# A change to a kernel

A Trainium2 kernel in raw Bass. Each change is traced through the code before it is run; then its result is given, and at the end why.

## The inputs

From the reference program:

~~~python
D_MODEL = 1024
BATCH = 1
SEQ = 1024
DEPTH = 2
DEC_BATCH = 8
DEC_SEQ = 4
PAST_LEN = 4096
PAGE_SIZE = 128
D_HEAD = 64
H_SB = 8
H_DSA = 8
KV_DSA = 2
H_IDX = 8
D_IDX = 64
DSA_TOPK = 256
Q_BLOCK = 128
ROPE_THETA = 10000.0
RK_N = 64
RK_H = D_MODEL // RK_N
RK_DECAY_LORA = 64
RK_AAA_LORA = 64
RK_GATE_LORA = 160
RK_GN_EPS = 64e-5
D_FF = 2816
CONV_W = 3
NORM_EPS = 1e-6
N_ATT_LAYERS = (DEPTH + 1) // 2
N_RWKV_LAYERS = DEPTH // 2
ATT_WIDTH = (H_SB + H_DSA) * D_HEAD
SPLIT_SIZES = (H_SB * D_HEAD, H_SB * D_HEAD, H_SB * D_HEAD,
               H_DSA * D_HEAD, KV_DSA * D_HEAD, KV_DSA * D_HEAD,
               H_IDX * D_IDX, D_IDX, H_IDX)
SPLIT_POINTS = [int(s) for s in np.cumsum(SPLIT_SIZES)[:-1]]
ATT_IN = int(sum(SPLIT_SIZES))
kernel_name = 'sb_dsa_rwkv7_convffn_step'
~~~

The reference program's inputs, by name, type and shape:

~~~text
x_prompt: float32 [1, 1024, 1024]
x_sample: float32 [8, 4, 1024]
cache_sb_k: float32 [1, 320, 128, 8, 64]
cache_sb_v: float32 [1, 320, 128, 8, 64]
cache_dsa_k: float32 [1, 320, 128, 2, 64]
cache_dsa_v: float32 [1, 320, 128, 2, 64]
cache_idx_k: float32 [1, 320, 128, 64]
page_table: int32 [8, 32]
state_wkv: float32 [1, 8, 16, 64, 64]
state_shift: float32 [1, 8, 1024]
state_ffn_conv: float32 [2, 8, 2, 5632]
norm_mix_pre: float32 [2, 1024]
norm_mix_post: float32 [2, 1024]
norm_ffn_pre: float32 [2, 1024]
norm_ffn_post: float32 [2, 1024]
att_w_in: float32 [1, 1024, 2888]
att_w_out: float32 [1, 1024, 1024]
rk_mix: float32 [1, 6, 1024]
rk_w_r: float32 [1, 1024, 1024]
rk_w_k: float32 [1, 1024, 1024]
rk_w_v: float32 [1, 1024, 1024]
rk_w_o: float32 [1, 1024, 1024]
rk_w0: float32 [1, 1024]
rk_w1: float32 [1, 1024, 64]
rk_w2: float32 [1, 64, 1024]
rk_a0: float32 [1, 1024]
rk_a1: float32 [1, 1024, 64]
rk_a2: float32 [1, 64, 1024]
rk_g1: float32 [1, 1024, 160]
rk_g2: float32 [1, 160, 1024]
rk_k_k: float32 [1, 1024]
rk_k_a: float32 [1, 1024]
rk_r_k: float32 [1, 16, 64]
rk_ln_w: float32 [1, 1024]
rk_ln_b: float32 [1, 1024]
ffn_w_up: float32 [2, 1024, 5632]
ffn_conv_w: float32 [2, 3, 5632]
ffn_conv_b: float32 [2, 5632]
ffn_w_down: float32 [2, 2816, 1024]
~~~

## The kernel

This version passes the check below. Parts that the changes do not touch are left out, as marked.

~~~python
from contextlib import ExitStack
import concourse.bass as bass
from concourse import mybir
F32 = mybir.dt.float32
BF16 = mybir.dt.bfloat16
I32 = mybir.dt.int32
ACT = mybir.ActivationFunctionType
ALU = mybir.AluOpType
AX = mybir.AxisListType
P = 128
D = 1024
KD = D // P
SEQ = 1024
NT = SEQ // P
NB, NQ = 8, 4
NS = NB * NQ
T = SEQ + NS
NCH = 3
CW = T // NCH
# ... lines 20 to 22 left out
DH = 64
HP = 4
D_FF = 2816
KF = D_FF // P
EPS = 1e-6
FILL = -1e30
TOPK = 256
LOW = -3e38
OFF_KA, OFF_VA, OFF_QB, OFF_KB, OFF_VB, OFF_QI, OFF_KI, OFF_WI = 512, 1024, 1536, 2048, 2176, 2304, 2816, 2880
class Link:
    def __init__(self, eng, sem):
        self.eng, self.sem, self.base, self.n, self.start = eng, sem, 0, 0, 0
    def __call__(self, ins):
        ins.then_inc(self.sem, 1)
        self.n += 1
        self.eng.wait_ge(self.sem, self.base + self.n)
    def enter(self, i, per):
        self.start = self.base + self.n
        self.base, self.n = i * per + self.start, 0
    def leave(self, times, per):
        assert self.n == per, (self.n, per)
        self.base, self.n = self.start + times * per, 0
class Stage:
    def __init__(self, nc, name):
        self.nc, self.name, self.sems = nc, name, []
# ... lines 48 to 50 left out
    def sb(self, name, shape, dt=F32):
        return self.ctx.enter_context(self.nc.sbuf_tensor(f"{self.name}_{name}", shape, dt))
    def ps(self, name, shape, dt=F32):
        return self.ctx.enter_context(self.nc.psum_tensor(f"{self.name}_{name}", shape, dt))
    def sem(self, name):
        s = self.nc.alloc_semaphore(f"{self.name}_{name}")
        self.sems.append(s)
        return s
# ... lines 59 to 102 left out
        raw = [s.ps(f"raw{i}", [P, KD, P]) for i in range(2)]
        even = [s.ps(f"even{i}", [P, KD, P]) for i in range(2)]
        loaded = [s.sem(f"loaded{t}") for t in range(NT + 1)]
        (gained, tabled, followed, squared, rooted, inverted, normed, turned, even_turned, copied, even_copied) = (s.sem(x) for x in (
            "gained", "tabled", "followed", "squared", "rooted", "inverted", "normed", "turned", "even_turned", "copied", "even_copied"))
# ... lines 108 to 206 left out
def stage_project(nc, K, name, rounds, hT, A, w, done_too=None, junk=None):
    with Stage(nc, name) as s:
        cos, sin, half = K.tables
        acc = [s.ps(f"acc{u}", [P, NCH, 512]) for u in range(2)]
        w_loaded = [s.sem(f"w_loaded{u}") for u in range(2)]
        product, taken, steps = s.sem("product"), s.sem("taken"), s.sem("steps")
# ... lines 213 to 339 left out
    at = sum((t + 1) * P for t in CHOOSING if t < qt)
# ... lines 341 to 344 left out
        kept = [free[:, i * SEQ:(i + 1) * SEQ] for i in range(3)]
        prod = [s.ps(f"prod{i}", [P, 1024]) for i in range(3)]
        product, relued, weighed, turned, laid, followed = (s.sem(x) for x in ("product", "relued", "weighed", "turned", "laid", "followed"))
# ... lines 348 to 408 left out
        self.done = 0
# ... lines 410 to 416 left out
        at = sum((qt + 1) * P for qt in CHOOSING[:t])
# ... lines 418 to 432 left out
        first = 3 + self.n
# ... lines 434 to 436 left out
        bit, at = 30 - (r - first) // self.PER, (r - first) % self.PER
# ... lines 438 to 456 left out
def stage_stick_prompt(nc, K, A, oT):
    steps = [(i, qc, lt) for i in range(HP) for qc in range(2) for lt in range(qc * 4 + 3, -1, -1)]
    M = len(steps)
    R = 3
    first = [m for m in range(M) if steps[m][2] == steps[m][1] * 4 + 3]
# ... lines 462 to 473 left out
        (z_ready, exp_r, capped, ln_r, sp_ready, masked, added, summed, w_ready, w_masked, w_used, o_taken, zeroed) = (s.sem(x) for x in (
            "z_ready", "exp", "capped", "ln", "sp_ready", "masked", "added", "summed", "w_ready", "w_masked", "w_used", "o_taken", "zeroed"))
# ... lines 476 to 621 left out
        (product, masked_r, negated, expd, inverted, scaled, p_turned, p_taken_a, p_taken_v, o_ready, o_taken, laid) = (s.sem(x) for x in (
            "product", "masked", "negated", "expd", "inverted", "scaled", "p_turned", "p_taken_a", "p_taken_v", "o_ready", "o_taken", "laid"))
# ... lines 624 to 634 left out
            def multiply(u):
                qt, p = units[u]
                if u >= 2:
                    pe.wait_ge(masked_r, u - 1)
                h = order(p)
                r, g = h % 4, h // 4
                rows = slice(g * DH, g * DH + DH)
                for a in range(0, width(qt), 512):
                    b = min(a + 512, width(qt))
                    last = pe.matmul(prod[u % 2][:, a:b], A.qb[rows, r, qt * P:(qt + 1) * P], A.kb[rows, 0, a:b], start=True, stop=True)
                last.then_inc(product, 1)
# ... lines 646 to 786 left out
    steps = []
    for half in range(2):
# ... lines 789 to 1057 left out
def stage_index_sample(nc, K, A, I, own):
# ... lines 1059 to 1061 left out
    CH = G * PAGE
    HK = CH // 2
# ... lines 1064 to 1069 left out
        ring = s.sb("ring", [P, NR, G, DH])
# ... lines 1071 to 1078 left out
        acc = [s.ps(f"acc{i}", [P, 512]) for i in range(2)]
        misc = acc[1]
        (built, laid, small, small_taken, steps, turned, copied, product, relued, chunk_done, chunk_taken) = (
            s.sem(x) for x in ("built", "laid", "small", "small_taken", "steps", "turned", "copied", "product",
                               "relued", "chunk_done", "chunk_taken"))
# ... lines 1084 to 1243 left out
def stage_sparse_sample(nc, K, A, I, O, oT):
# ... lines 1245 to 1247 left out
    CH = G * PAGE
# ... lines 1249 to 1254 left out
    with Stage(nc, "ssparse") as s:
# ... lines 1256 to 1266 left out
        acc = [s.ps(f"acc{i}", [P, 512]) for i in range(2)]
# ... lines 1268 to 1314 left out
        def _(pe):
# ... lines 1316 to 1331 left out
            def logits(g):
# ... lines 1333 to 1340 left out
                pe.matmul(acc[g % 2][:, :], bias_rows(half), bias[:, c * CH:(c + 1) * CH], start=False, stop=True,
                          skip_group_check=True).then_inc(x_prod, 1)
# ... lines 1343 to 1361 left out
            def values(half, c):
# ... lines 1363 to 1366 left out
                for u in range(G if c < NC else 1):
                    for b4 in range(4):
                        dst = o[b4 * NS:(b4 + 1) * NS, 0:P]
                        at = u * P + b4 * NS
                        if c == NC:
                            if b4 == 0:
                                pe.wait_ge(new_v, 16)
                            last = pe.matmul(dst, turned_w[0:NQ, n % 2, at:at + NS], vnew[:, half * 4 + b4, :], start=False, stop=True,
                                             skip_group_check=True)
# ... lines 1376 to 1382 left out
                        last = pe.matmul(dst, turned_w[:, n % 2, at:at + NS], vring(v % VR)[:, u, :], start=(c == 0 and u == 0), stop=False,
                                         skip_group_check=True)
# ... lines 1385 to 1456 left out
        def _(dve):
            link = Link(dve, steps)
# ... lines 1459 to 1519 left out
class Lead:
# ... lines 1521 to 1530 left out
            self.mixed = s.sem("mixed")
    def store(self, act):
        if self.keep:
            src, dram, dram_new = self.keep
# ... lines 1535 to 1561 left out
def stage_linear(nc, K, name, src, kt, loads, n, dst, lead=None, first=None, follow=None):
    per = min(n, 2)
    with Stage(nc, name) as s:
        w = [first if u == 0 and first is not None else s.sb(f"w{u}", [P, kt, P]) for u in range(per)]
        acc = [s.ps(f"acc{u}", [P, NCH, 512]) for u in range(per)]
        w_loaded = [s.sem(f"w_loaded{u}") for u in range(per)]
        product, taken, followed = s.sem("product"), s.sem("taken"), s.sem("followed")
# ... lines 1569 to 1573 left out
        def _(sp):
# ... lines 1575 to 1585 left out
            if follow:
# ... lines 1587 to 1589 left out
                sp.wait_ge(followed, 16 * len(follow))
# ... lines 1591 to 1595 left out
        def _(pe):
            lead.turn(pe, K)
            with pe.Fori(0, n // per) as i:
                for u in range(per):
                    pe.wait_ge(w_loaded[u], 16 * n_loads * (i + 1))
# ... lines 1601 to 1607 left out
                    last.then_inc(product, 1)
        @block.vector
        def _(dve):
            dve.sem_inc(taken, per)
            lead.mix(dve)
            lead.copy(dve)
            with dve.Fori(0, n // per) as i:
                for u in range(per):
                    dve.wait_ge(product, per * i + u + 1)
                    out = dst[:, bass.ds(per * i + u, 1), :].rearrange("p o (c n) -> p (o c) n", c=NCH)
                    dve.tensor_copy(out, chunks(acc[u])).then_inc(taken, 1)
def column_loads(w, kt):
    W = w.rearrange("(k p) n -> p k n", p=P)
    return lambda i: [(W[:, :, bass.ds(i * P, P)], slice(0, P), slice(0, kt))]
def attention_out_loads(w):
    W = w[0:HP * P].rearrange("(k p) n -> p k n", p=P)
    S = w[HP * P:].rearrange("(g r d) n -> g d r n", g=2, r=HP)
# ... lines 1625 to 1627 left out
class Taps:
    def __init__(self, conv_w, conv_b, state, taps, stateT):
        self.conv_w, self.conv_b, self.state, self.taps, self.stateT = conv_w, conv_b, state, taps, stateT
# ... lines 1631 to 1638 left out
    def turn(self, pe, K, acc):
        M = 2 * KF
# ... lines 1641 to 1646 left out
    def take(self, dve, acc):
        dve.wait_ge(self.turned, 1)
        dve.tensor_copy(self.taps[:, :, :].rearrange("p j m -> p (j m)"), acc[:, 2, 0:8 * KF])
        dve.tensor_copy(self.stateT.rearrange("p (u m) n -> p u (m n)", u=2), acc[:, 0:2, 0:KF * 16]).then_inc(self.taken, 1)
class Ends:
    def __init__(self, last_u, out_p, out_s, dst):
        self.last_u, self.out_p, self.out_s = last_u, out_p, out_s
        self.rows = dst[:, 2:KD, :].rearrange("p k t -> p (k t)")
    def allocate(self, s):
        self.turned, self.taken, self.stored = s.sem("ends_turned"), s.sem("ends_taken"), s.sem("ends_stored")
    def turn(self, pe, K, acc):
        for g in range(2 * KF // 4):
            if g >= NCH:
                pe.wait_ge(self.taken, g - NCH + 1)
            for m in range(4):
                last = pe.transpose(acc[0:18, g % NCH, m * P:(m + 1) * P], self.last_u[:, g * 4 + m, :], K.ident[:, :])
            last.then_inc(self.turned, 1)
    def take(self, dve, acc):
        for g in range(2 * KF // 4):
            dve.wait_ge(self.turned, g + 1)
            dve.tensor_copy(self.rows[0:18, g * 512:(g + 1) * 512], acc[0:18, g % NCH, :]).then_inc(self.taken, 1)
    def store(self, act):
# ... lines 1669 to 1675 stand in the diff
        inverse = [s.sb(f"inverse{i}", [P, CW]) for i in range(2)]
        gcol = s.sb("gcol", [P, KD])
        acc = [s.ps(f"acc{u}", [P, NCH, 512]) for u in range(2)]
        power = [s.ps(f"power{i}", [P, 512]) for i in range(2)]
        w_loaded = [s.sem(f"w_loaded{u}") for u in range(2)]
        (product, taken, squared, summed, gained, fetched, rooted, inverted, spread, scaled, added, spread_taken, followed) = (s.sem(x) for x in (
            "product", "taken", "squared", "summed", "gained", "fetched", "rooted", "inverted", "spread", "scaled", "added", "spread_taken",
            "followed"))
        n_loads = len(loads(0))
        for part in (taps, ends):
            if part:
                part.allocate(s)
        block = s.block()
        @block.sync
        def _(sp):
            if first is not None:
                sp.sem_inc(w_loaded[0], 16 * n_loads)
            for n in range(KD):
                if n > 0 or first is None:
                    if n >= 2:
                        sp.wait_ge(product, n - 1)
                    for dram, rows, ks in loads(n):
                        sp.dma_start(w[n % 2][rows, ks, :], dram).then_inc(w_loaded[n % 2], 16)
                if n == 1:
                    with nc.allow_non_contiguous_dma(reason="8 KiB of gains, one per partition"):
# ... lines 1701 to 1716 stand in the diff
                pe.matmul(bank[:, :], K.zeros16[:, 0:P], K.zeros16[:, :], start=True, stop=False, skip_group_check=True)
            def sums(i, n):
                pe.wait_ge(squared, KD * i + n + 1)
                for c in range(NCH):
                    last = pe.matmul(power[i][32 * c:32 * c + 32, 0:CW], K.ones[:, 0:32], square[:, n % 2, c * CW:(c + 1) * CW], start=False,
                                     stop=(n == KD - 1), skip_group_check=True)
                last.then_inc(summed, 1)
            def spread_rows(i):
                pe.wait_ge(inverted, i + 1)
                for c in range(NCH):
                    last = pe.matmul(acc[i][:, c, 0:CW], K.ones[32 * c:32 * c + 1, :], inverse[i][32 * c:32 * c + 1, :], start=True, stop=True)
                last.then_inc(spread, 1)
            for n in range(KD):
                pe.wait_ge(w_loaded[n % 2], 16 * n_loads * (n // 2 + 1))
                if n == 1 and ends:
                    ends.turn(pe, K, acc[1])
                    pe.wait_ge(ends.taken, 2 * KF // 4)
                if n >= 2:
                    pe.wait_ge(taken, n - 1)
                for c in range(NCH):
                    for k in range(kt):
                        last = pe.matmul(acc[n % 2][:, c, 0:CW], w[n % 2][:, k, :], src[:, k, c * CW:(c + 1) * CW],
                                         start=(k == 0), stop=(k == kt - 1))
                last.then_inc(product, 1)
                if n >= 1:
                    sums(0, n - 1)
            sums(0, KD - 1)
            pe.wait_ge(taken, KD)
            spread_rows(0)
            if taps:
                taps.turn(pe, K, acc[1])
            if gain_next is not None:
                for k in range(KD):
                    sums(1, k)
                if taps:
                    pe.wait_ge(taps.taken, 1)
                spread_rows(1)
        @block.scalar
        def _(act):
# ... lines 1756 to 1763 left out
            act.activation(inverse[0][0:96, :], power[0][0:96, 0:CW], ACT.Sqrt, bias=K.eps[0:96, 0:1], scale=1.0 / D).then_inc(rooted, 1)
            if gain_next is not None:
                for k in range(KD):
                    act.wait_ge(added, k + 1)
                    act.wait_ge(summed, KD + k - 1)
                    act.activation(square[:, k % 2, :], x_out[:, k, :], ACT.Square).then_inc(squared, 1)
                act.wait_ge(summed, 2 * KD)
                act.activation(inverse[1][0:96, :], power[1][0:96, 0:CW], ACT.Sqrt, bias=K.eps[0:96, 0:1], scale=1.0 / D).then_inc(rooted, 1)
                act.wait_ge(spread, 2)
                act.activation(row3(K.rstd[:, :]), chunks(acc[1]), ACT.Copy).then_inc(spread_taken, 1)
        @block.vector
        def _(dve):
            if ends:
                ends.take(dve, acc[1])
            for n in range(KD):
                dve.wait_ge(product, n + 1)
                if n == 2 and ends:
                    dve.wait_ge(ends.stored, 32)
# ... lines 1782 to 1785 left out
            dve.wait_ge(gained, 16 if gain_next is None else 32)
            if fetch is not None:
                dve.wait_ge(fetched, 16)
            dve.wait_ge(spread, 1)
            def add(k):
                dve.wait_ge(scaled, k + 1)
                dve.tensor_tensor(x_out[:, k, :], x_in[:, k, :], dst[:, k, :], ALU.add).then_inc(added, 1)
            for k in range(KD):
                dve.scalar_tensor_tensor(out=row3(dst[:, k, :]), in0=row3(dst[:, k, :]), scalar=gcol[:, k:k + 1], in1=chunks(acc[0]),
                                         op0=ALU.mult, op1=ALU.mult).then_inc(scaled, 1)
                if k >= 1:
                    add(k - 1)
                if k == 4 and taps:
                    taps.take(dve, acc[1])
            add(KD - 1)
# ... lines 1801 to 1894 stand in the diff
    def __init__(self, nc, c, K, I, O, layer):
        self.nc, self.K, self.I, self.O, self.layer = nc, K, I, O, layer
        self.stack = c.enter_context(ExitStack())
        tensor = self.stack.enter_context
# ... lines 1899 to 1904 stand in the diff
    def follow(self):
        return [(self.w_up[:, :, :], up_first(self.I.ffn_w_up[self.layer]))]
    def run(self, x, h, gain_next):
        nc, K, I, O, layer = self.nc, self.K, self.I, self.O, self.layer
# ... lines 1909 to 1920 stand in the diff
        rows = s.sb("rows", [P, 2, D])
        tp = [s.ps(f"tp{i}", [P, KD, P]) for i in range(2)]
        turned, taken = s.sem("turned"), s.sem("taken")
        stored = [s.sem(f"stored{i}") for i in range(2)]
        block = s.block()
        @block.tensor
        def _(pe):
            for t in range(NT + 1):
                n = P if t < NT else NS
# ... lines 1930 to 1953 left out
CHUNK = 64
# ... lines 1955 to 1961 left out
def stage_rwkv_vectors(nc, K, I, x, h, xx, V, E, B, prev, O, follow):
    n_vec = len(VECTORS)
    with Stage(nc, "vec") as s:
# ... lines 1965 to 1967 left out
        ends = s.sb("ends", [P, KD, 1 + NB])
# ... lines 1969 to 1972 left out
        made, spread, followed, scaled, shifted = (s.sem(n) for n in ("made", "spread", "followed", "scaled", "shifted"))
        loaded, turned, taken, picked, stored = (s.sem(x) for x in ("loaded", "turned", "taken", "picked", "stored"))
        block = s.block()
        src = [I.rk_mix[0][j] for j in range(6)] + [x[0] for x in (I.rk_w0, I.rk_a0, I.rk_k_k, I.rk_k_a)]
# ... lines 1977 to 1985 left out
        def _(sp):
# ... lines 1987 to 1989 left out
            for dst_w, dram in follow:
                sp.dma_start(dst_w, dram).then_inc(followed, 16)
# ... lines 1992 to 1995 left out
            sp.dma_start(O.shift_p[0], last_row[0:1, :]).then_inc(stored, 16)
            sp.dma_start(O.shift_s[0], last_row[1:1 + NB, :]).then_inc(stored, 16)
            sp.wait_ge(stored, 32)
            sp.wait_ge(spread, 16 * (NCH - 1))
# ... lines 2000 to 2041 left out
def stage_lora(nc, K, name, m, w1, second, rank, inner, bias, outer, dst, lead, follow=()):
    parts = [(a, min(P, rank - a)) for a in range(0, rank, P)]
    with Stage(nc, name) as s:
        w2 = s.sb("w2", [P, len(parts), D])
        t = [K.rstd if i == 0 else s.sb(f"t{i}", [P, T]) for i in range(len(parts))]
        acc = [s.ps(f"acc{i}", [P, NCH, 512]) for i in range(2)]
        loaded, product, taken, followed = s.sem("loaded"), s.sem("product"), s.sem("taken"), s.sem("followed")
# ... lines 2049 to 2098 left out
def sums_of_heads(pe, E, bank, k, src):
    for c in range(NCH):
        last = pe.matmul(bank[32 * c:32 * c + 16, 0:CW], E[:, k, :], src[:, c * CW:(c + 1) * CW], start=False, stop=(k == KD - 1),
                         skip_group_check=True)
# ... lines 2103 to 2105 left out
        last = pe.matmul(bank3[:, c, 0:CW], B[32 * c:32 * c + 16, k, :], rows[32 * c:32 * c + 16, :], start=True, stop=True)
    return last
def stage_keys(nc, K, V, E, B, k_, a_, kk, bb, kf, S):
    VK, VA = VECTORS.index("k_k"), VECTORS.index("k_a")
    with Stage(nc, "keys") as s:
# ... lines 2111 to 2115 left out
        (squared, summed, rooted, steps, kf_half, kk_made, bb_made, spread_made, turned, row_taken, stored_row) = (s.sem(x) for x in (
            "squared", "summed", "rooted", "steps", "kf_half", "kk_made", "bb_made", "spread_made", "turned", "row_taken",
            "stored_row"))
# ... lines 2119 to 2172 left out
        def _(dve):
            link = Link(dve, steps)
# ... lines 2175 to 2198 left out
def stage_recurrence(nc, K, I, S, O, yrow, y, scratch):
    H = 16
    C2 = 2 * CHUNK
    with Stage(nc, "scan") as s:
        rate, bb, kf, v, L, minus = (s.sb(x, [P, KD, P]) for x in ("rate", "bb", "kf", "v", "L", "exp_minus"))
        AR = s.sb("AR", [P, 3, KD, P])
# ... lines 2205 to 2218 left out
        U = s.ps("u", [P, 8, 512])
        names = ("r", "rate", "kk", "bb", "kf", "v")
        QR = DH // 4
        new = {n: spare[:, 4 * D + i * NQ * DH:4 * D + (i + 1) * NQ * DH].rearrange("p (q j) -> p q j", q=NQ) for i, n in enumerate(names)}
# ... lines 2223 to 2632 left out
        def _(dve):
# ... lines 2634 to 2662 left out
            def take_big(t, q):
# ... lines 2664 to 2667 left out
                for a in range(2):
                    bank = U[:, 4 + q % 2 * 2 + a, :].rearrange("p (k j x n) -> p k j x n", k=2, j=2, x=2)
# ... lines 2670 to 2693 left out
            def take_transitions(t):
                for n in range(2):
                    dve.wait_ge(g_made, 2 * t + n + 1)
                    ks = slice(4 * n, 4 * n + 4)
                    for c in range(2):
                        bank = U[:, 6 - 2 * n + c, :].rearrange("p (k x n) -> p k x n", k=4, x=2)
# ... lines 2700 to 2745 left out
            done = 0
            for t in range(NT + 1):
# ... lines 2748 to 2752 left out
                done = some(done, sample_share(t, 0))
                for l in range(1, NLV):
# ... lines 2755 to 2770 left out
                    done = some(done, sample_share(t, l))
# ... lines 2772 to 2774 left out
def stage_rwkv_out(nc, K, S, V, E, B, yrow, r, kf, y, follow):
    VR, VW, VB = (VECTORS.index(x) for x in ("r_k", "ln_w", "ln_b"))
    with Stage(nc, "gn") as s:
# ... lines 2778 to 2782 left out
        rstd, bonus = s.sb("rstd", [P, CW]), s.sb("bonus", [P, CW])
# ... lines 2784 to 2848 left out
        def _(act):
# ... lines 2850 to 2859 left out
            act.activation(bonus[0:96, :], dot[0:96, 0:CW], ACT.Copy).then_inc(bonus_taken, 1)
        @block.vector
        def _(dve):
# ... lines 2863 to 2866 left out
            dve.tensor_copy(y[:, :, SEQ:T], mid[1][:, 0, 0:KD * NS].rearrange("p (k n) -> p k n", k=KD)).then_inc(row_taken, 1)
# ... lines 2868 to 2873 left out
            dve.reciprocal(rstd[0:96, :], rstd[0:96, :]).then_inc(inverted, 1)
            def scale(k):
                dve.wait_ge(rstd_spread, k + 1)
                dve.wait_ge(moved, KD)
                dve.scalar_tensor_tensor(out=row3(y[:, k, :]), in0=row3(y[:, k, :]), scalar=V[:, VW, k:k + 1], in1=chunks(mid[0]),
                                         op0=ALU.mult, op1=ALU.mult).then_inc(scaled, 1)
# ... lines 2880 to 2884 left out
            def shift(k):
                dve.wait_ge(scaled, k + 1)
                dve.wait_ge(weighed, k + 1)
                dve.scalar_tensor_tensor(out=y[:, k, :], in0=y[:, k, :], scalar=V[:, VB, k:k + 1], in1=v[:, k, :],
                                         op0=ALU.add, op1=ALU.add).then_inc(shifted, 1)
            def gate(k):
# ... lines 2891 to 2899 left out
def rwkv(nc, K, I, O, x, h, F):
    S = Names()
    S.r, S.rate, S.kk, S.bb, S.kf, S.v, S.g, S.x = (
        nc.dram_tensor(f"s_{n}", (P, KD, T), F32).ap() for n in ("r", "rate", "kk", "bb", "kf", "v", "g", "x"))
    S.new = {n: nc.dram_tensor(f"s_{n}_new", (NS, D), F32).ap() for n in ("r", "rate", "kk", "bb", "kf", "v")}
    yrow = nc.dram_tensor("s_y_new", (NS, D), F32).ap()
    with ExitStack() as outer:
# ... lines 2907 to 2909 left out
        with ExitStack() as c:
# ... lines 2911 to 2913 left out
            def first(w):
# ... lines 2915 to 2919 left out
            m, z = (c.enter_context(nc.sbuf_tensor(n, [P, KD, T], F32)) for n in ("mixed", "projected"))
# ... lines 2921 to 2928 left out
            stage_lora(nc, K, "lg", m, lg1, I.rk_g2[0], 160, ACT.Sigmoid, None, ACT.Copy, x,
                       lead(5, (z, S.rate, S.new["rate"]), idle))
            stage_lora(nc, K, "la", m, la1, I.rk_a2[0], 64, ACT.Copy, V[:, VECTORS.index("a0"), :], ACT.Sigmoid, z,
                       lead(4, (x, S.g, None)), first(I.rk_w_k[0]))
            stage_linear(nc, K, "rk", m, KD, column_loads(I.rk_w_k[0], KD), KD, xx, lead(2), w0)
            stage_keys(nc, K, V, E, B, xx, z, h, m, x, S)
        stage_recurrence(nc, K, I, S, O, yrow, h, x)
        with ExitStack() as c:
            with ExitStack() as c2:
                r = c2.enter_context(nc.sbuf_tensor("receptance", [P, KD, T], F32))
# ... lines 2939 to 2945 stand in the diff
    ctx = ExitStack()
    def sb(c, name, shape, dt=F32):
        return c.enter_context(nc.sbuf_tensor(name, shape, dt))
    with ctx:
        K.ones, K.ident = sb(ctx, "ones", [P, P]), sb(ctx, "ident", [P, P])
        K.eps = sb(ctx, "eps", [P, 1])
        K.zeros16 = sb(ctx, "zeros16", [P, 512], BF16)
        K.x_save = nc.dram_tensor("x_save", (P, KD, T), F32).ap()
        K.saved = nc.alloc_semaphore("x_saved")
        oT = sb(ctx, "oT", [P, KD, T])
        with ExitStack() as att:
# ... lines 2957 to 2972 left out
            with ExitStack() as c:
                A.va, A.vb, A.wi = sb(c, "va", [P, HP, T]), sb(c, "vb", [P, 1, T]), sb(c, "wi", [8, T])
                with ExitStack() as c2:
                    hT = sb(c2, "hT", [P, KD, T])
                    W = I.att_w_in[0].rearrange("(k p) n -> p k n", p=P)
                    index, others = input_rounds(W, A)
                    free = oT[:, :, :].rearrange("p k t -> p (k t)")
# ... lines 2980 to 2992 left out
            K.step_keys_in = [nc.alloc_semaphore(f"step_keys_in{i}") for i in range(STEP_PAGES)]
            K.unit_keys_in = [nc.alloc_semaphore(f"unit_keys_in{i}") for i in range(UNITS_AHEAD)]
            own = A.scores[:, 0:STEP_PAGES // 2 * 512].rearrange("p (i n) -> p i n", n=512)
            stage_index_sample(nc, K, A, I, own)
            stage_stick_sample(nc, K, A, I, O, oT, own)
            stage_sparse_sample(nc, K, A, I, O, oT)
        h = sb(ctx, "h", [P, KD, T])
        K.rstd, K.gain = sb(ctx, "rstd", [P, T]), sb(ctx, "gain", [P, KD])
        x = oT
        with ExitStack() as c:
# ... lines 3003 to 3009 stand in the diff
            rwkv(nc, K, I, O, x, h, F)
            F.run(x, h, None)
        stage_y(nc, K, "y", x, O.y_prompt, O.y_sample)
NAMES = ['x_prompt', 'x_sample', 'cache_sb_k', 'cache_sb_v', 'cache_dsa_k', 'cache_dsa_v', 'cache_idx_k', 'page_table',
         'state_wkv', 'state_shift', 'state_ffn_conv', 'norm_mix_pre', 'norm_mix_post', 'norm_ffn_pre', 'norm_ffn_post',
         'att_w_in', 'att_w_out', 'rk_mix', 'rk_w_r', 'rk_w_k', 'rk_w_v', 'rk_w_o', 'rk_w0', 'rk_w1', 'rk_w2',
         'rk_a0', 'rk_a1', 'rk_a2', 'rk_g1', 'rk_g2', 'rk_k_k', 'rk_k_a', 'rk_r_k', 'rk_ln_w', 'rk_ln_b',
         'ffn_w_up', 'ffn_conv_w', 'ffn_conv_b', 'ffn_w_down']
OUTS = [('y_prompt', (1, SEQ, D)), ('y_sample', (NB, NQ, D)),
# ... lines 3019 to 3023 left out
def kernel(x_prompt, x_sample, cache_sb_k, cache_sb_v, cache_dsa_k, cache_dsa_v, cache_idx_k, page_table,
# ... lines 3025 to 3047 left out
    I, O, K = Names(), Names(), Names()
# ... lines 3049 to 3052 left out
     I.rk_r_k, I.rk_ln_w, I.rk_ln_b, I.ffn_w_up, I.ffn_conv_w, I.ffn_conv_b, I.ffn_w_down) = (aps[n] for n in NAMES)
    (O.y_prompt, O.y_sample, O.sb_k_p, O.sb_k_s, O.sb_v_p, O.sb_v_s, O.dsa_k_p, O.dsa_k_s, O.dsa_v_p,
     O.dsa_v_s, O.idx_k_p, O.idx_k_s, O.wkv_p, O.wkv_s, O.shift_p, O.shift_s, O.ffn_conv_p, O.ffn_conv_s) = (outs[n] for n, _ in OUTS)
    K.cos, K.sin = aps["rope_cos"], aps["rope_sin"]
# ... lines 3057 to 3059 left out
~~~

## The check

Each version is built for the chip and then run in the instruction-level simulator with its race detector on. The run must end, and the outputs must be finite and agree with the reference within bounds. A version can fail by a data race, a semaphore race, a deadlock, NaN or inf, wrong values, a read of memory that it has not written, or a refusal by the build. The simulator fills memory that was never written with NaN and refuses most reads of bytes that still belong to an earlier tile.

## Change 1, to the kernel above

~~~diff
--- before.py
+++ after.py
@@ -1669,7 +1669,7 @@
         act.wait_ge(self.taken, 2 * KF // 4)
         act.dma_start(self.out_p.rearrange("b w n -> (b w) n"), self.rows[0:2, 0:2 * D_FF]).then_inc(self.stored, 16)
         act.dma_start(self.out_s.rearrange("b w n -> (b w) n"), self.rows[2:18, 0:2 * D_FF]).then_inc(self.stored, 16)
-def stage_out(nc, K, name, src, kt, loads, dst, x_in, x_out, gain, gain_next, fetch=None, first=None, taps=None, ends=None, follow=()):
+def stage_out(nc, K, name, src, kt, loads, dst, x_in, x_out, gain, gain_next, fetch=None, first=None, taps=None, ends=None, follow=(), save=None):
     with Stage(nc, name) as s:
         w = [first if u == 0 and first is not None else s.sb(f"w{u}", [P, kt, P]) for u in range(2)]
         square = s.sb("square", [P, 2, T])
@@ -1701,16 +1701,20 @@
                         sp.dma_start(gcol[:, :], gain.rearrange("(k p) -> p k", p=P)).then_inc(gained, 16)
                         if gain_next is not None:
                             sp.dma_start(K.gain[:, :], gain_next.rearrange("(k p) -> p k", p=P)).then_inc(gained, 16)
-                    if fetch is not None:
-                        sp.dma_start(x_in[:, :, :], fetch).then_inc(fetched, 16)
                     if taps:
                         taps.load(sp)
+                if n == 2 and fetch is not None:
+                    sp.dma_start(x_in[:, :, :], fetch).then_inc(fetched, 16)
             if follow:
                 sp.wait_ge(product, KD - 1)
                 for dst_w, dram in follow:
                     sp.dma_start(dst_w, dram).then_inc(followed, 16)
                 sp.wait_ge(followed, 16 * len(follow))
             sp.wait_ge(gained, 16 if gain_next is None else 32)
+            if save is not None:
+                for k in range(KD):
+                    sp.wait_ge(added, k + 1)
+                    sp.dma_start(save[0][:, k, :], x_out[:, k, :]).then_inc(save[1], 16)
         @block.tensor
         def _(pe):
             for bank in power:
@@ -1801,94 +1805,233 @@
             if gain_next is not None:
                 dve.wait_ge(rooted, 2)
                 dve.reciprocal(inverse[1][0:96, :], inverse[1][0:96, :]).then_inc(inverted, 1)
-def stage_ffn_up(nc, K, name, w_up, x, hT, taps, stateT, last_u, hidden, first, follow):
+GROUPS = 4
+GP, GS = SEQ // GROUPS, NS // GROUPS
+GW = GP + GS
+HALF = 2 * GW
+HK = KD // 2
+PRODUCTS = 7
+def stage_ffn_up(nc, K, name, w_up, x, saved, hT, taps, stateT, last_u, hidden, first, follow):
     W = w_up.rearrange("(k p) n -> p k n", p=P)
     UW = 2 + SEQ + NB * 6
     CO = UW - 2
     S0 = 2 + SEQ
-    SP2 = SEQ - 2 * CW
+    PAIRS = KF // 2
     with Stage(nc, name) as s:
-        w = [first, s.sb("w1", [P, KD, P])]
+        raw = [[first if (par, u) == (0, 0) else s.sb(f"w{par}{u}", [P, KD, P]) for u in range(2)] for par in range(2)]
         ubuf = [s.sb(f"u{u}", [P, UW]) for u in range(2)]
         cbuf = [s.sb(f"c{u}", [P, UW]) for u in range(2)]
-        acc = [s.ps(f"acc{u}", [P, NCH, 512]) for u in range(2)]
-        w_loaded = [s.sem(f"w_loaded{u}") for u in range(2)]
-        product, evacuated, conved, gelued, steps, zeroed, scaled, followed = (s.sem(x) for x in (
-            "product", "evacuated", "conved", "gelued", "steps", "zeroed", "scaled", "followed"))
+        free = x[:, :, :].rearrange("p k t -> p (k t)")
+        t1, t2, t4 = (free[:, i * HK * HALF:(i + 1) * HK * HALF].rearrange("p (k n) -> p k n", k=HK) for i in range(3))
+        mixes = free[:, 3 * HK * HALF:3 * HK * HALF + 4 * HK * P].rearrange("p (i k n) -> p i k n", i=4, k=HK)
+        s1, s2, s3, s4 = (mixes[:, i] for i in range(4))
+        p1 = K.rstd[:, 0:HALF].rearrange("p (g n) -> p g n", g=2)
+        u2 = K.rstd[:, HALF:2 * HALF].rearrange("p (g n) -> p g n", g=2)
+        u3 = s.sb("u3", [P, 2, GW])
+        lower, upper = slice(0, HK), slice(HK, KD)
+        b11, t3, b21, b22 = hT[:, lower, 0:HALF], hT[:, lower, HALF:T], hT[:, upper, 0:HALF], hT[:, upper, HALF:T]
+        acc = {n: s.ps(f"acc_{n}", [P, 2, 512]) for n in "abcd"}
+        w_loaded = [[s.sem(f"w_loaded{par}{u}") for u in range(2)] for par in range(2)]
+        product, copied, first_done, evac, mixed, tmade, conved, gelued, kept, steps, zeroed, scaled, followed = (s.sem(n) for n in (
+            "product", "copied", "first_done", "evac", "mixed", "tmade", "conved", "gelued", "kept", "steps", "zeroed", "scaled", "followed"))
+        s.sems.append(saved)
         block = s.block()
-        def per_seq(ap, a, b):
+        def done(j, n):
+            return PRODUCTS * j + n + 1
+        def ev(j, n):
+            return 8 * j + n + 1
+        def seqs(ap, a, b):
             return ap.rearrange("p (b t) -> p b t", b=NB)[:, :, a:b]
+        def prompt_cols(u, half):
+            return ubuf[u][:, 2 + half * 2 * GP:2 + (half + 1) * 2 * GP].rearrange("p (g n) -> p g n", g=2)
+        def sample_cols(u, half):
+            four = ubuf[u][:, S0:UW].rearrange("p (b t) -> p b t", b=NB)[:, 4 * half:4 * half + 4, 2:6]
+            return four.rearrange("p (g b) t -> p g b t", g=2)
+        def main(t):
+            return t[:, :, 0:GP]
+        def tail(t):
+            return t[:, :, GP:GW].rearrange("p g (b t) -> p g b t", t=NQ)
+        def bank(n):
+            return acc[n][:, :, 0:GW]
         @block.sync
         def _(sp):
-            sp.sem_inc(w_loaded[0], 16)
-            sp.dma_start(w[1][:, :, :], W[:, :, D_FF:D_FF + P]).then_inc(w_loaded[1], 16)
-            with sp.Fori(0, KF - 1) as j:
-                for u in range(2):
-                    sp.wait_ge(product, 2 * j + u + 1)
-                    sp.dma_start(w[u][:, :, :], W[:, :, bass.ds(j * P + u * D_FF + P, P)]).then_inc(w_loaded[u], 16)
+            sp.sem_inc(w_loaded[0][0], 16)
+            sp.dma_start(raw[0][1][:, :, :], W[:, :, D_FF:D_FF + P]).then_inc(w_loaded[0][1], 16)
+            for u in range(2):
+                sp.dma_start(raw[1][u][:, :, :], W[:, :, u * D_FF + P:u * D_FF + 2 * P]).then_inc(w_loaded[1][u], 16)
+            with sp.Fori(0, PAIRS - 1) as i:
+                for par in range(2):
+                    j = 2 * i + par
+                    sp.wait_ge(product, done(j, 6))
+                    sp.wait_ge(mixed, 4 * j + 4)
+                    for u in range(2):
+                        sp.dma_start(raw[par][u][:, :, :], W[:, :, bass.ds(j * P + 2 * P + u * D_FF, P)]).then_inc(w_loaded[par][u], 16)
+            sp.wait_ge(product, done(KF - 1, 3))
             for dst_w, dram in follow:
                 sp.dma_start(dst_w, dram).then_inc(followed, 16)
             sp.wait_ge(followed, 16 * len(follow))
         @block.tensor
         def _(pe):
-            with pe.Fori(0, KF) as j:
-                for u in range(2):
-                    pe.wait_ge(w_loaded[u], 16 * (j + 1))
-                    pe.wait_ge(evacuated, 2 * j + u + 1)
-                    for c in range(NCH):
-                        for k in range(KD):
-                            if u == 0:
-                                pe.wait_ge(scaled, c * KD + k + 1)
-                            last = pe.matmul(acc[u][:, c, 0:CW], w[u][:, k, :], hT[:, k, c * CW:(c + 1) * CW],
-                                             start=(k == 0), stop=(k == KD - 1))
-                    last.then_inc(product, 1)
+            pe.sem_inc(product, 1)
+            def multiply(n, weights, moving, begin):
+                for g in range(2):
+                    for k in range(HK):
+                        last = pe.matmul(acc[n][:, g, 0:GW], weights[:, k, :], moving[:, k, g * GW:(g + 1) * GW], start=begin and k == 0,
+                                         stop=k == HK - 1, skip_group_check=True)
+                last.then_inc(product, 1)
+            with pe.Fori(0, PAIRS) as i:
+                for par in range(2):
+                    j = 2 * i + par
+                    gate, value = raw[par]
+                    pe.wait_ge(w_loaded[par][0], 16 * (i + 1))
+                    pe.wait_ge(first_done, j + 1)
+                    pe.wait_ge(scaled, 3 * HK)
+                    multiply("a", gate[:, lower, :], b11, True)
+                    pe.wait_ge(mixed, 4 * j + 1)
+                    pe.wait_ge(tmade, 1)
+                    pe.wait_ge(evac, ev(j, 0))
+                    multiply("d", s1, t1, True)
+                    pe.wait_ge(mixed, 4 * j + 2)
+                    pe.wait_ge(tmade, 3)
+                    multiply("b", s2, t2, True)
+                    pe.wait_ge(mixed, 4 * j + 3)
+                    multiply("c", s3, t3, True)
+                    pe.wait_ge(copied, j + 1)
+                    multiply("a", gate[:, upper, :], b21, False)
+                    pe.wait_ge(tmade, 4)
+                    pe.wait_ge(evac, ev(j, 2))
+                    multiply("c", value[:, upper, :], t4, False)
+                    pe.wait_ge(mixed, 4 * j + 4)
+                    pe.wait_ge(evac, ev(j, 4))
+                    multiply("d", s4, b22, False)
         @block.scalar
         def _(act):
             act.wait_ge(zeroed, 2)
-            act.sem_inc(evacuated, 2)
+            act.sem_inc(first_done, 1)
+            act.sem_inc(kept, 1)
             with act.Fori(0, KF) as j:
+                act.wait_ge(product, done(j, 1))
+                act.wait_ge(evac, ev(j, 0))
+                act.wait_ge(tmade, 4)
+                act.activation(p1, bank("a"), ACT.Copy).then_inc(copied, 1)
                 for u in range(2):
                     m = bass.ds(j + u * KF, 1)
-                    act.wait_ge(product, 2 * j + u + 1)
-                    act.wait_ge(conved, 2 * j + u + 1)
-                    act.activation(ubuf[u][:, 2:2 + 2 * CW].rearrange("p (c n) -> p c n", c=2), acc[u][:, 0:2, 0:CW], ACT.Copy)
-                    act.activation(ubuf[u][:, 2 + 2 * CW:S0], acc[u][:, 2, 0:SP2], ACT.Copy)
-                    new = acc[u][:, 2, SP2:CW]
-                    act.activation(per_seq(ubuf[u][:, S0:UW], 2, 6), new.rearrange("p (b t) -> p b t", b=NB), ACT.Copy)
-                    act.activation(per_seq(ubuf[u][:, S0:UW], 0, 2), stateT[:, m, :].rearrange("p o (b t) -> p (o b) t", b=NB), ACT.Copy)
-                    act.activation(last_u[:, m, 0:2], acc[u][:, 2, SP2 - 2:SP2].rearrange("p (o t) -> p o t", o=1), ACT.Copy)
-                    act.activation(last_u[:, m, 2:18].rearrange("p o (b t) -> p (o b) t", b=NB), per_seq(new, 2, 4), ACT.Copy)\
-                       .then_inc(evacuated, 1)
+                    act.activation(seqs(ubuf[u][:, S0:UW], 0, 2), stateT[:, m, :].rearrange("p o (b t) -> p (o b) t", b=NB), ACT.Copy)
+                act.wait_ge(product, done(j, 5))
+                act.activation(prompt_cols(0, 0), main(bank("a")), ACT.Copy)
+                act.activation(sample_cols(0, 0), tail(bank("a")), ACT.Copy).then_inc(first_done, 1)
                 act.wait_ge(conved, 2 * j + 3)
                 act.activation(cbuf[0][:, 0:CO], cbuf[0][:, 0:CO], ACT.Gelu_apprx_tanh).then_inc(gelued, 1)
+                for u in range(2):
+                    m = bass.ds(j + u * KF, 1)
+                    act.activation(last_u[:, m, 0:2], ubuf[u][:, S0 - 2:S0].rearrange("p (o t) -> p o t", o=1), ACT.Copy)
+                    ins = act.activation(last_u[:, m, 2:18].rearrange("p o (b t) -> p (o b) t", b=NB), seqs(ubuf[u][:, S0:UW], 4, 6), ACT.Copy)
+                ins.then_inc(kept, 1)
         @block.vector
         def _(dve):
-            for c in range(NCH):
-                at = slice(c * CW, (c + 1) * CW)
-                for k in range(KD):
-                    dve.scalar_tensor_tensor(out=hT[:, k, at], in0=x[:, k, at], scalar=K.gain[:, k:k + 1], in1=K.rstd[:, at],
-                                             op0=ALU.mult, op1=ALU.mult).then_inc(scaled, 1)
+            link = Link(dve, steps)
+            def scale_half(k, half):
+                at = slice(half * 2 * GP, (half + 1) * 2 * GP)
+                out = hT[:, k, half * HALF:(half + 1) * HALF].rearrange("p (g n) -> p g n", g=2)[:, :, 0:GP]
+                dve.scalar_tensor_tensor(out=out, in0=x[:, k, at].rearrange("p (g n) -> p g n", g=2), scalar=K.gain[:, k:k + 1],
+                                         in1=K.rstd[:, at].rearrange("p (g n) -> p g n", g=2), op0=ALU.mult, op1=ALU.mult).then_inc(scaled, 1)
+            def scale_samples(k):
+                out = hT[:, k, :].rearrange("p (g n) -> p g n", g=GROUPS)[:, :, GP:GW]
+                dve.scalar_tensor_tensor(out=out, in0=x[:, k, SEQ:T].rearrange("p (g n) -> p g n", g=GROUPS), scalar=K.gain[:, k:k + 1],
+                                         in1=K.rstd[:, SEQ:T].rearrange("p (g n) -> p g n", g=GROUPS), op0=ALU.mult, op1=ALU.mult)\
+                   .then_inc(scaled, 1)
+            def mix_weights(par, i, j):
+                gate, value = raw[par]
+                if i == 0:
+                    dve.tensor_tensor(s1, value[:, lower, :], value[:, upper, :], ALU.add).then_inc(mixed, 1)
+                    dve.wait_ge(mixed, 4 * j + 1)
+                elif i == 1:
+                    dve.tensor_tensor(s2, s1, gate[:, lower, :], ALU.subtract).then_inc(mixed, 1)
+                elif i == 2:
+                    dve.tensor_tensor(s3, value[:, lower, :], gate[:, lower, :], ALU.subtract).then_inc(mixed, 1)
+                else:
+                    dve.tensor_tensor(s4, gate[:, upper, :], s2, ALU.subtract).then_inc(mixed, 1)
+            for k in range(HK):
+                scale_half(k, 0)
+                scale_samples(k)
+            for k in range(HK):
+                scale_half(k, 1)
+            for k in range(HK, KD):
+                scale_half(k, 0)
+                scale_half(k, 1)
+                scale_samples(k)
+            dve.wait_ge(scaled, 3 * KD)
+            dve.wait_ge(saved, 16 * KD)
+            dve.tensor_tensor(t1, t3, b11, ALU.subtract).then_inc(tmade, 1)
+            for u in range(2):
+                dve.wait_ge(w_loaded[0][u], 16)
+            mix_weights(0, 0, 0)
+            dve.wait_ge(tmade, 1)
+            dve.tensor_tensor(t3, t3, b22, ALU.subtract).then_inc(tmade, 1)
+            mix_weights(0, 1, 0)
+            dve.wait_ge(tmade, 2)
+            dve.tensor_tensor(t2, b11, t3, ALU.subtract).then_inc(tmade, 1)
+            mix_weights(0, 2, 0)
+            dve.wait_ge(tmade, 3)
+            dve.tensor_tensor(t4, b21, t2, ALU.subtract).then_inc(tmade, 1)
             for u in range(2):
                 dve.memset(ubuf[u][:, 0:2], 0.0).then_inc(zeroed, 1)
-            dve.sem_inc(conved, 2)
-            link = Link(dve, steps)
-            with dve.Fori(0, KF) as j:
-                link.enter(j, 8)
-                for u in range(2):
-                    m = bass.ds(j + u * KF, 1)
-                    tap = [taps[:, i, m] for i in range(4)]
-                    dve.wait_ge(evacuated, 2 * j + u + 3)
-                    c = cbuf[u][:, 0:CO]
-                    link(dve.tensor_scalar(c, ubuf[u][:, 0:CO], tap[0], tap[3], ALU.mult, ALU.add))
-                    link(dve.scalar_tensor_tensor(out=c, in0=ubuf[u][:, 1:1 + CO], scalar=tap[1], in1=c, op0=ALU.mult, op1=ALU.add))
-                    link(dve.scalar_tensor_tensor(out=c, in0=ubuf[u][:, 2:2 + CO], scalar=tap[2], in1=c, op0=ALU.mult, op1=ALU.add))
-                    dve.sem_inc(conved, 1)
+            dve.sem_inc(conved, 1)
+            dve.sem_inc(evac, 1)
+            def convolve(u, j):
+                m = bass.ds(j + u * KF, 1)
+                tap = [taps[:, i, m] for i in range(4)]
+                c = cbuf[u][:, 0:CO]
+                link(dve.tensor_scalar(c, ubuf[u][:, 0:CO], tap[0], tap[3], ALU.mult, ALU.add))
+                link(dve.scalar_tensor_tensor(out=c, in0=ubuf[u][:, 1:1 + CO], scalar=tap[1], in1=c, op0=ALU.mult, op1=ALU.add))
+                link(dve.scalar_tensor_tensor(out=c, in0=ubuf[u][:, 2:2 + CO], scalar=tap[2], in1=c, op0=ALU.mult, op1=ALU.add))
+                dve.sem_inc(conved, 1)
+            def one_pair(i, par, last):
+                j = 2 * i + par
+                dve.wait_ge(product, done(j, 0))
+                dve.wait_ge(mixed, 4 * j + 3)
+                mix_weights(par, 3, j)
+                dve.wait_ge(copied, j + 1)
+                dve.wait_ge(product, done(j, 3))
+                dve.wait_ge(evac, ev(j, 0))
+                dve.tensor_tensor(u2, p1, bank("b"), ALU.add).then_inc(evac, 1)
+                dve.wait_ge(product, done(j, 4))
+                dve.wait_ge(evac, ev(j, 1))
+                dve.tensor_tensor(u3[:, :, :], u2, bank("c"), ALU.add).then_inc(evac, 1)
+                dve.wait_ge(evac, ev(j, 2))
+                dve.wait_ge(kept, j + 1)
+                dve.tensor_tensor(prompt_cols(1, 1), main(u3), main(bank("d")), ALU.add).then_inc(evac, 1)
+                dve.tensor_tensor(sample_cols(1, 1), tail(u3), tail(bank("d")), ALU.add).then_inc(evac, 1)
+                if not last:
+                    after = i if par == 0 else i + 1
+                    for u in range(2):
+                        dve.wait_ge(w_loaded[1 - par][u], 16 * (after + 1))
+                    dve.wait_ge(mixed, 4 * j + 4)
+                    for q in range(3):
+                        mix_weights(1 - par, q, j + 1)
+                dve.wait_ge(product, done(j, 6))
+                dve.tensor_tensor(prompt_cols(1, 0), main(u3), main(bank("c")), ALU.add).then_inc(evac, 1)
+                dve.tensor_tensor(sample_cols(1, 0), tail(u3), tail(bank("c")), ALU.add).then_inc(evac, 1)
+                dve.wait_ge(evac, ev(j, 6))
+                dve.wait_ge(first_done, j + 2)
+                convolve(1, j)
+                dve.wait_ge(product, done(j, 7))
+                dve.tensor_tensor(prompt_cols(0, 1), main(u2), main(bank("d")), ALU.add).then_inc(evac, 1)
+                dve.tensor_tensor(sample_cols(0, 1), tail(u2), tail(bank("d")), ALU.add).then_inc(evac, 1)
+                dve.wait_ge(evac, ev(j, 8))
+                convolve(0, j)
                 dve.wait_ge(gelued, j + 1)
                 out = hidden[:, bass.ds(j, 1), :].rearrange("p o t -> p (o t)")
                 link(dve.tensor_tensor(out[:, 0:SEQ], cbuf[0][:, 0:SEQ], cbuf[1][:, 0:SEQ], ALU.mult))
-                link(dve.tensor_tensor(out[:, SEQ:T].rearrange("p (b t) -> p b t", b=NB), per_seq(cbuf[0][:, S0:UW], 0, 4),
-                                       per_seq(cbuf[1][:, S0:UW], 0, 4), ALU.mult))
-            link.leave(KF, 8)
+                link(dve.tensor_tensor(out[:, SEQ:T].rearrange("p (b t) -> p b t", b=NB), seqs(cbuf[0][:, S0:UW], 0, 4),
+                                       seqs(cbuf[1][:, S0:UW], 0, 4), ALU.mult))
+            with dve.Fori(0, PAIRS - 1) as i:
+                link.enter(i, 16)
+                for par in range(2):
+                    one_pair(i, par, False)
+            link.leave(PAIRS - 1, 16)
+            for par in range(2):
+                one_pair(PAIRS - 1, par, par == 1)
 def up_first(w_up):
     return w_up.rearrange("(k p) n -> p k n", p=P)[:, :, 0:P]
 class Ffn:
@@ -1899,6 +2042,9 @@
         self.taps = tensor(nc.sbuf_tensor(f"taps{layer}", [P, 4, 2 * KF], F32))
         self.stateT = tensor(nc.sbuf_tensor(f"stateT{layer}", [P, 2 * KF, 16], F32))
         self.w_up = tensor(nc.sbuf_tensor(f"w_up_first{layer}", [P, KD, P], F32))
+        self.x_save = nc.dram_tensor(f"x_between{layer}", (P, KD, T), F32).ap()
+        self.saved = nc.alloc_semaphore(f"x_between_saved{layer}")
+        self.keep_x = (self.x_save, self.saved)
     def prepare(self):
         I, layer = self.I, self.layer
         return Taps(I.ffn_conv_w[layer], I.ffn_conv_b[layer], I.state_ffn_conv[layer], self.taps, self.stateT[:, :, :])
@@ -1909,12 +2055,12 @@
         with ExitStack() as c:
             hidden = c.enter_context(nc.sbuf_tensor(f"hidden{layer}", [P, KF, T], F32))
             last_u = c.enter_context(nc.sbuf_tensor(f"last_u{layer}", [P, 2 * KF, 18], F32))
-            w_down = c.enter_context(nc.sbuf_tensor(f"w_down_first{layer}", [P, KF, P], F32))
+            w_down = x[:, :, :].rearrange("p k t -> p (k t)")[:, 0:KF * P].rearrange("p (k n) -> p k n", k=KF)
             first_down = I.ffn_w_down[layer].rearrange("(k p) n -> p k n", p=P)[:, :, 0:P]
-            stage_ffn_up(nc, K, f"fup{layer}", I.ffn_w_up[layer], x, h, self.taps, self.stateT, last_u, hidden, self.w_up,
+            stage_ffn_up(nc, K, f"fup{layer}", I.ffn_w_up[layer], x, self.saved, h, self.taps, self.stateT, last_u, hidden, self.w_up,
                          [(w_down[:, :, :], first_down)])
             stage_out(nc, K, f"fdown{layer}", hidden, KF, column_loads(I.ffn_w_down[layer], KF), h, x, x, I.norm_ffn_post[layer], gain_next,
-                      first=w_down, ends=Ends(last_u, O.ffn_conv_p[layer], O.ffn_conv_s[layer], h))
+                      fetch=self.x_save, first=w_down, ends=Ends(last_u, O.ffn_conv_p[layer], O.ffn_conv_s[layer], h))
         self.stack.close()
 def stage_y(nc, K, name, x, out_p, out_s):
     with Stage(nc, name) as s:
@@ -2939,7 +3085,7 @@
                 stage_rwkv_out(nc, K, S, V, E, B, yrow, r, x, h, [(F.w_up[:, :, :], I.rk_w_o[0].rearrange("(k p) n -> p k n", p=P)[:, :, 0:P])])
             z = c.enter_context(nc.sbuf_tensor("mixer_out", [P, KD, T], F32))
             stage_out(nc, K, "ro", h, KD, column_loads(I.rk_w_o[0], KD), z, x, x, I.norm_mix_post[1], I.norm_ffn_pre[1], fetch=S.x, first=F.w_up,
-                      taps=F.prepare(), follow=F.follow())
+                      taps=F.prepare(), follow=F.follow(), save=F.keep_x)
 class Names:
     pass
 def build(nc, I, O, K):
@@ -3003,7 +3149,7 @@
             F = Ffn(nc, c, K, I, O, 0)
             with nc.sbuf_tensor("x_again", [P, KD, T], F32) as x_again:
                 stage_out(nc, K, "aout", oT, KD, attention_out_loads(I.att_w_out[0]), h, x_again, x, I.norm_mix_post[0], I.norm_ffn_pre[0],
-                          fetch=K.x_save, taps=F.prepare(), follow=F.follow())
+                          fetch=K.x_save, taps=F.prepare(), follow=F.follow(), save=F.keep_x)
             F.run(x, h, I.norm_mix_pre[1])
         with ExitStack() as c:
             F = Ffn(nc, c, K, I, O, 1)
~~~

### Trace

1. The hunks, in order.
 - `stage_out` signature: gains `save=None`.
 - `stage_out` SP queue: the `fetch` DMA into `x_in` moves from round n = 1 to round n = 2. A save loop of KD DMAs is added, each waiting on `added`.
 - `stage_ffn_up`: rewritten as a seven-product block scheme. It uses `raw` (four weight tiles), t1, t2, t4 and s1..s4 inside `x`, p1 and u2 inside `K.rstd`, t3 inside `hT`, four two-bank PSUM tiles a, b, c, d, and new semaphores.
 - `Ffn.__init__`: DRAM `x_save` and semaphore `saved`.
 - `Ffn.run`: `w_down` becomes a view of `x`; `fdown` gets `fetch=self.x_save`.
 - The `ro` and `aout` calls gain `save=F.keep_x`.

2. Sizes. GW = 256 + 8 = 264, HALF = 528, HK = 4. t1 is floats 0..2112 of x, t2 2112..4224, t4 4224..6336, and mixes 6336..8384, of 8448. PSUM: four tiles of two banks make eight. `raw` owns three 4 KiB tiles where one stood and u3 adds 2112 bytes, while the 11264-byte `w_down` is gone. Space does not grow.

3. Is x safe to overwrite in `stage_ffn_up`? `saved` gets 16 from each of 8 DMAs, and DVE has `dve.wait_ge(saved, 16 * KD)` = 128 before t1. The full total leaves no partial reading. `dve.wait_ge(scaled, 3 * KD)` = 24 also precedes it. p1 is first written by ACT after `tmade` 4, which follows all scaling reads of `K.rstd`.

4. Does PE start too early? The first product needs b11 (lower k, half 0, samples). `scaled` 12 covers 8 instructions of the first loop and 4 of the second. t1, t2 and t4 wait on `tmade` 1, 3 and 4. The upper blocks come after `tmade` 4, so after `scaled` 24.

5. Product counts: PE adds 1 first, so after m products of round j `product` is 7j + m + 1 = done(j, m). The order is a, d, b, c, a, c, d. For j = 0: DVE waits done 1, makes s4 (`mixed` 4); ACT waits 2 and copies a; DVE waits 4, makes u2 (`evac` 2); waits 5, makes u3 (`evac` 3); d is read (`evac` 5); PE's second c waits ev(0,2) = 3 and second d waits ev(0,4) = 5. No cycle appears. At j = 10, the s1..s3 rewrite follows done(10,4) = 75, after d, b and c; s4's rewrite waits done(11,0) = 78 = done(10,7).

6. Weight reloads: SP waits done(j,6) and `mixed` 4j + 4, covering the readers of `raw[par]`. For par = 1, DVE asks 16·(i+2) on parity 0, which SP's load in trip i supplies. At i = 10 no next mix is made after j = 21. The link count is 8 per j, 16 per trip, as in `enter(i, 16)`.

7. Convolution guards: `conved` reaches 2j + 3 after both convolutions of j, which ACT's gelu awaits; `kept` j + 1 guards `ubuf` against ACT's `last_u` reads. These match.

8. Algebra. With gate = (A11, A12) and value = (A21, A22), s3 = A21 − A11 and t3 = B12 − B22 are both negated, so p7 is right; t2 = B22 − B12 + B11; t4 = B21 − t2, the negated form. The value row's half 0 must be u2 + p7 + A22·t4. Code: `u3 = u2 + bank c`, then `multiply("c", value[:, upper, :], t4, False)`, then `main(u3) + main(bank("c"))`. Does the second product overwrite c? `start=begin and k == 0` is False, and p7's matmuls set the written bits in those columns; the Trainium skill states for PSUM that a matmul without the first flag adds where the bit is set. No start on bank c intervenes. So c holds p7 + A22·t4 and the sum is u2 + 2·p7 + A22·t4. p7 is counted twice, a value error. Bank a (p1 + p2) and bank d (p5 + p3) do want accumulation and are right.

9. The `w_down` view: 22·128 = 2816 floats at the head of x, overlapping t1 and part of t2. SP loads it after `product >= done(21, 3)` = 151, when a, d and b of the last round are complete, the last readers of t1 and t2. That load is ordered.

10. `fdown` then runs with `first=w_down` and `x_in = x`. `w = [first if u == 0 and first is not None else s.sb(...) ...]`, so w[0] is x floats 0..2816 for the whole stage, not just round 0. SP at n = 2: waits `product >= 1`, issues `loads(2)` into `w[n % 2]` = w[0], then with no wait `sp.dma_start(x_in[:, :, :], fetch)`, all of x. Could the shared queue order the two writes? The Trainium skill says two DMAs on one queue may complete out of order and only the completion semaphore orders them; there is no wait between.

11. Even if they landed in issue order, PE's round 2 waits only `w_loaded[0]` and reads w[0], while the fetch writes the same bytes and raises `fetched`, which PE never awaits. Rounds 4 and 6 reload w[0] as well: n = 4 waits `product >= 3`, not `fetched`, so weights also overwrite restored x. DVE waits `fetched` only before the adds, long afterwards. Nothing closes this. The `product >= 1` wait frees w[0] from round 0 alone.

12. The other `fetch` users: `aout` fetches into `x_again`, and `ro` has w[0] = `F.w_up`, separate from x. Both are clean. Save DMAs read `x_out[:, k, :]` after `added` k + 1.

13. Ranking. The unordered DMA writes in `fdown0`, and PE's read against the fetch, occur on every schedule and should be reported by the race detector during the run. The doubled p7 would show only in the final comparison. The forecast is a data race on the shared head of x.

Verdict before the run: it fails with a data race (chance of passing: 2 in 100).

### Result

The version failed with a data race.

~~~text
RaceCondition: Single-core race (core 0)
WRITE(oT) without proper synchronization with prior op WRITE(oT) that updates fdown0_w_loaded0 to 32, but this WRITE only waited on fdown0_w_loaded0 >= 16 since its last clear or decrement (378 increments before that are not counted). Both are SDMA packets (numbered per (queue, engine) ring, over the whole run, in the order their producers registered them): prior is packets on HWDGE queue of SP (qSPDynamicHW) engines 0,1,2,3,4,5,6,7,8,9,10,11,12,13,14,15 (#1040 on engine 0); current is packets on HWDGE queue of SP (qSPDynamicHW) engines 0,1,2,3,4,5,6,7,8,9,10,11,12,13,14,15 (#1041 on engine 0) [cut]
Prior Instruction I-22971 :  SP DMACopy wait:S[fdown0_product]>=1 out=[dt.float32@oT_set:[[8448, 128], [128, 22], [1, 128]]] in=[dt.float32@in_ffn_w_down_set+256:[[1024, 128], [131072, 22], [1, 128]]] queue=qSPDynamicHW mode=Copy oob_is_err=True cce_op=AluOpType.bypass single_packet=False ant_dge_precooked=True  update:S[fdown0_w_loaded0]+=16
Current Instruction I-22972 :  SP DMACopy out=[dt.float32@oT_set:[[8448, 128], [1, 8448]]] in=[dt.float32@x_between0_set:[[8448, 128], [1, 8448]]] queue=qSPDynamicHW mode=Copy oob_is_err=True cce_op=AluOpType.bypass single_packet=False ant_dge_precooked=True  update:S[fdown0_fetched]+=16
~~~

## Trying a fix

Steps 10 and 11 found this fault. `fdown0_w_loaded0` reaching 32 is the round 2 weight load into `w[0]`; `fdown0_fetched` is the fetch of 8448 floats over all of `x`. The head of x is lent for round 0 only, so later even rounds need their own tile. Step 8's doubled product is mended too.

~~~diff
--- before.py
+++ after.py
@@ -1670,7 +1670,7 @@
         act.dma_start(self.out_p.rearrange("b w n -> (b w) n"), self.rows[0:2, 0:2 * D_FF]).then_inc(self.stored, 16)
         act.dma_start(self.out_s.rearrange("b w n -> (b w) n"), self.rows[2:18, 0:2 * D_FF]).then_inc(self.stored, 16)
-def stage_out(nc, K, name, src, kt, loads, dst, x_in, x_out, gain, gain_next, fetch=None, first=None, taps=None, ends=None, follow=(), save=None):
+def stage_out(nc, K, name, src, kt, loads, dst, x_in, x_out, gain, gain_next, fetch=None, first=None, taps=None, ends=None, follow=(), save=None, lent=False):
     with Stage(nc, name) as s:
-        w = [first if u == 0 and first is not None else s.sb(f"w{u}", [P, kt, P]) for u in range(2)]
+        w = [first if u == 0 and first is not None and not lent else s.sb(f"w{u}", [P, kt, P]) for u in range(2)]
         square = s.sb("square", [P, 2, T])
         inverse = [s.sb(f"inverse{i}", [P, CW]) for i in range(2)]
@@ -1740,5 +1740,6 @@
                 for c in range(NCH):
                     for k in range(kt):
-                        last = pe.matmul(acc[n % 2][:, c, 0:CW], w[n % 2][:, k, :], src[:, k, c * CW:(c + 1) * CW],
+                        weights = first if n == 0 and first is not None else w[n % 2]
+                        last = pe.matmul(acc[n % 2][:, c, 0:CW], weights[:, k, :], src[:, k, c * CW:(c + 1) * CW],
                                          start=(k == 0), stop=(k == kt - 1))
                 last.then_inc(product, 1)
@@ -1901,5 +1902,5 @@
                     pe.wait_ge(tmade, 4)
                     pe.wait_ge(evac, ev(j, 2))
-                    multiply("c", value[:, upper, :], t4, False)
+                    multiply("c", value[:, upper, :], t4, True)
                     pe.wait_ge(mixed, 4 * j + 4)
                     pe.wait_ge(evac, ev(j, 4))
@@ -2061,5 +2062,5 @@
                          [(w_down[:, :, :], first_down)])
             stage_out(nc, K, f"fdown{layer}", hidden, KF, column_loads(I.ffn_w_down[layer], KF), h, x, x, I.norm_ffn_post[layer], gain_next,
-                      fetch=self.x_save, first=w_down, ends=Ends(last_u, O.ffn_conv_p[layer], O.ffn_conv_s[layer], h))
+                      fetch=self.x_save, first=w_down, ends=Ends(last_u, O.ffn_conv_p[layer], O.ffn_conv_s[layer], h), lent=True)
         self.stack.close()
 def stage_y(nc, K, name, x, out_p, out_s):
~~~

Round 0 alone reads `w_down` in x, and the fetch follows `product >= 1`, so no later load or matmul touches those bytes. The extra 11264-byte tile exists only in `fdown`, where the removed `w_down` tile used to stand, so space should hold. Starting bank c afresh is safe after ev(j, 2), when u3 has taken p7. The remaining risk is a wrong value or race later in the run that the first stop hid. Chance of passing: 83 in 100.

The patched version passed the check.

The run confirms that the patched version meets the check as a whole; it was not run on a chip. The patch cures the race: round 2's weights no longer land in `x`. It gives up the tile space saved in `fdown`, and p7 no longer stays in bank c. No run shows that the `True` hunk was needed; only the code does. Adding bank c to `u2` instead of `u3` was another place to mend.

## Why change 1 failed

The deciding rule is in the Trainium skill: two DMAs on one queue may finish writing out of order, and only the completion semaphore orders them.

A chip would be harmed. The same bytes must hold both round 2's weights and the restored `x`, so either landing order loses one of them.

In the earlier passing kernel `w_down` was a separate tensor and `fdown` had no fetch, so neither write could meet the other.

The trace in hindsight. The forecast of the trace was right, and step 10 decided it.

Step 11 is false in "PE's round 2 waits only `w_loaded[0]`": PE also runs `pe.wait_ge(taken, n - 1)`, that is `taken >= 1`. Neither wait covers `fetched`, so its conclusion stands. The clash of PE's read with the fetch was not reported.

Step 8's second fault follows from the code, but its effect on the outputs was not run. The patched version does not have it: it starts the second product of bank c afresh.

To carry over. When a weight tile becomes a view of a tensor that the same stage restores by DMA, list every round that reuses the tile, and check that the restore waits for the last use, by completion semaphore.
